# A change to a kernel

A Trainium2 kernel in Tile for eight cores. Each change is traced through the code before it is run; then its result is given, and at the end why.

## The inputs

From the reference program:

~~~python
D_MODEL = 2048
BATCH = 1
SEQ = 512
DEPTH = 1
CHUNK = 64
Q_BLOCK = 128
SB_HEAD_DIM = 64
SB_WIDTH = D_MODEL // 2
SB_HEADS = SB_WIDTH // SB_HEAD_DIM
CONV_GROUP_DIM = 64
CONV_WIDTH = D_MODEL // 4
CONV_GROUPS = CONV_WIDTH // CONV_GROUP_DIM
CONV_KERNEL = 31
SG_HEAD_DIM = 128
SG_WIDTH = D_MODEL // 4
SG_HEADS = SG_WIDTH // SG_HEAD_DIM
SG_CHUNK = 128
D_MIX = SB_WIDTH + CONV_WIDTH + SG_WIDTH
D_IN_PROJ = 3 * SB_WIDTH + 2 * CONV_WIDTH + 2 * SG_WIDTH
D_FF = ((8 * D_MODEL // 3 + 255) // 256) * 256
FFN_CONV_KERNEL = 3
EPS = 1e-6
kernel_name = 'hybrid_sb_conformer_sgmlp_block'
_first_inputs = setup_float32
_narrow_inputs = setup_float32
~~~

The reference program's inputs, by name, type and shape, before any split over the cores:

~~~text
x: bfloat16 [1, 512, 2048]
mix_norm: bfloat16 [1, 2048]
w_in: bfloat16 [1, 2048, 5120]
conv_w: bfloat16 [1, 31, 512]
conv_b: bfloat16 [1, 512]
conv_ln_g: bfloat16 [1, 512]
conv_ln_b: bfloat16 [1, 512]
sg_v_norm: bfloat16 [1, 512]
sg_w: bfloat16 [1, 4, 128, 128]
sg_b: bfloat16 [1, 4, 128]
merge_norm: bfloat16 [1, 2048]
w_out: bfloat16 [1, 2048, 2048]
ffn_norm: bfloat16 [1, 2048]
w_gate: bfloat16 [1, 2048, 5632]
w_up: bfloat16 [1, 2048, 5632]
ffn_conv_w: bfloat16 [1, 3, 5632]
ffn_conv_b: bfloat16 [1, 5632]
w_down: bfloat16 [1, 5632, 2048]
final_norm: bfloat16 [2048]
~~~

## The kernel

This version passes the check below. Parts that the changes do not touch are left out, as marked.

~~~python
from concourse import mybir
import concourse.bass as bass
from contextlib import ExitStack
BF = mybir.dt.bfloat16
F32 = mybir.dt.float32
F32R = mybir.dt.float32r
ACT = mybir.ActivationFunctionType
ALU = mybir.AluOpType
AX = mybir.AxisListType
ET = mybir.EngineType
EPS = 1e-6
KT = 16
CH = 256
PAD = 16
def input_shard_spec():
    a = ("core_a", "core_b", "hbm")
    return {
        "w_gate": (None, None, a),
        "w_up": (None, None, a),
        "w_down": (None, a, None),
        "w_out": (None, None, a),
        "ffn_norm": (None, a),
# ... lines 23 to 29 left out
class Merge:
    LAT = 0.17
    def __init__(self, banks=8):
        self.free = {}
        self.events = {}
        self.chains = []
        self.banks = banks
    def add(self, prio, gen):
        self.chains.append([prio, len(self.chains), gen, 0.0, None, None, None])
# ... lines 39 to 57 left out
        live = [c for c in self.chains if self._advance(c)]
# ... lines 59 to 98 left out
def kernel(tc, ins, outs):
    nc = tc.nc
    out = outs[0]
    V, S, T, G, SY = nc.vector, nc.scalar, nc.tensor, nc.gpsimd, nc.sync
    groups = [list(range(8))]
    S.preload_act_table_set("natural_log_exp_and_others")
    pid = nc.partition_id()
    head = pid // 2
    par = pid % 2
    with tc.sbuf_pool(name="cst", bufs=1) as cp, tc.sbuf_pool(name="wts", bufs=1) as wp, \
# ... lines 109 to 111 left out
        sa = stg.enter_context(tc.sbuf_pool(name="sa", bufs=1))
        late.enter_context(tc.manual_schedule(engines={ET.PE, ET.Activation, ET.DVE, ET.Pool, ET.SP}))
        def ps(name, dt=F32, n=512):
            return pp.tile([128, n], dt, name=name, tag="ps")
        x_in, w_in = ins["x"], ins["w_in"]
        xr = [sa.tile([128, 2048], BF, name=f"xrow{t}") for t in range(2)]
        xrow = xr * 2
        stg0 = sa.tile([16, 128], BF, name="stg0")
        stg1 = sa.tile([36, 64], BF, name="stg1")
        stg2 = sa.tile([4, 128], BF, name="stg2")
        stg3 = sa.tile([24, 128], BF, name="stg3")
        gv = cp.tile([128, 128], BF, name="gv")
        sgb = cp.tile([128, 128], BF, name="sgb")
        sgw = sa.tile([128, 128], BF, name="sgw")
        fg8 = sa.tile([8, 256], BF, name="fg8")
        r_cw, r_cb, r_lg, r_lb, r_mc, NR = 1, 0, 32, 33, 34, 35
        r_fn, r_ms, r_mg = 0, 2, 3
        G.memset(stg3[:], 0.0)
        def ld(out_, in_):
            SY.dma_start(out=out_, in_=in_)
        def ld_x(t):
            ld(xrow[t][:], x_in[0, 128 * t:128 * t + 128, :])
        def new_w(name):
            return sa.tile([128, KT, 128], BF, name=name)
        def ld_w(w, o, c, n):
            ld(w[:, :, o:o + n], w_in[0, :, bass.ds(c, n)].rearrange("(k p) c -> p k c", p=128))
        w_cv, w_q, w_k, w_u, w_v, w_vv = (new_w(f"w{i}") for i in range(6))
        fcw, fcb = ins["ffn_conv_w"], ins["ffn_conv_b"]
        ld_x(0)
        ld(stg0[:], ins["mix_norm"][0].rearrange("(k p) -> k p", p=128))
        ld(stg1[r_cw:r_cw + 31, :], ins["conv_w"][0])
        ld_x(1)
# ... lines 144 to 152 left out
        ld_w(w_k, 0, pid * 128 + 1024, 128)
        ld(stg2[r_fn:r_fn + 2, :], ins["ffn_norm"][0].rearrange("(k p) -> k p", p=128))
        ld(sgw[:], ins["sg_w"][0, bass.ds(head, 1), :, :].rearrange("o i j -> (o i) j"))
        ld_w(w_u, 0, head * 128 + 4096, 128)
        ld(gv[:], ins["sg_v_norm"][0:1, bass.ds(head * 128, 128)].to_broadcast([128, 128]))
        ld(sgb[:], ins["sg_b"][0, bass.ds(head, 1), :].to_broadcast([128, 128]))
        ld_w(w_v, 0, head * 128 + 4608, 128)
        recent = []
        def bulk(out_, in_):
            d = SY.dma_start(out=out_, in_=in_)
            if len(recent) >= 3:
                tc.add_manual_dep(d.ins, recent[-3].ins.name,
                                  mybir.DependencyInfo(mybir.DependencyClass.Sync, mybir.DependencyReason.DATA),
                                  reason="bound the bulk loads in flight")
            recent.append(d)
        xo = ap.tile([128, 4, 256], BF, name="xo")
        wo_a = wp.tile([128, 8, 256], BF, name="wo_a")
        wo_b = wp.tile([128, 4, 256], BF, name="wo_b")
        wo_c = wp.tile([128, 4, 256], BF, name="wo_c")
        wo = ins["w_out"]
        wg = [wp.tile([128, KT, n], BF, name=f"wg{i}") for i, n in enumerate((384, 320))]
        wu = [wp.tile([128, KT, n], BF, name=f"wu{i}") for i, n in enumerate((384, 320))]
        def loads():
            yield ("ev", "xp01", "xp11", "sq0", "sq1")
            ld_x(2)
            ld_w(w_vv, 0, pid * 128 + 2048, 128)
            for k in range(3):
                ld(stg3[5 * k:5 * k + 5, :], fcw[0, k, 0:640].rearrange("(j p) -> j p", p=128))
            ld_x(3)
            ld(stg3[15:18, 0:64], fcw[0, :, 640:704])
            ld(stg3[18:23, :], fcb[0, 0:640].rearrange("(j p) -> j p", p=128))
            bulk(xo[:], x_in[0, :, bass.ds(pid * 256, 256)].rearrange("(t p) c -> p t c", p=128))
            ld(stg3[23:24, 0:64], fcb[0:1, 640:704])
            ld(fg8[:], ins["final_norm"].rearrange("(b c) -> b c", c=256))
            bulk(wo_b[:], wo[0, 1024:1536, :].rearrange("(p f) c -> p f c", f=4))
            bulk(wo_c[:], wo[0, 1536:2048, :].rearrange("(k p) c -> p k c", p=128))
            bulk(wo_a[:], wo[0, 0:1024, :].rearrange("(k p) c -> p k c", p=128))
            for i, (c0, n) in enumerate(((0, 384), (384, 320))):
                for w, nm in ((wg, "w_gate"), (wu, "w_up")):
                    for q in range(4):
                        bulk(w[i][:, 4 * q:4 * q + 4, :],
                             ins[nm][0, 512 * q:512 * q + 512, c0:c0 + n].rearrange("(k p) c -> p k c", p=128))
            yield ("set", "loads")
        ident = cp.tile([128, 128], BF, name="ident")
        G.memset(ident[:], 1.0)
        G.affine_select(out=ident[:], in_=ident[:], pattern=[[-1, 128]], compare_op=ALU.is_equal, fill=0.0, base=0, channel_multiplier=1)
        identf = cp.tile([128, 128], F32, name="identf")
        neg = cp.tile([128, 128], BF, name="neg")
        G.memset(neg[:], 0.0)
        G.affine_select(out=neg[:], in_=neg[:], pattern=[[1, 128]], compare_op=ALU.is_gt, fill=-1e38, base=0, channel_multiplier=-1)
        trif = sa.tile([128, 128], F32, name="trif")
        G.memset(trif[:], -1.0)
        G.affine_select(out=trif[:], in_=trif[:], pattern=[[-1, 128]], compare_op=ALU.is_ge, fill=0.0, base=0, channel_multiplier=1)
        tri = cp.tile([128, 128], F32R, name="tri")
        negonef = sa.tile([128, 128], F32, name="negonef")
        G.memset(negonef[:], -1.0)
        negone = cp.tile([128, 128], F32R, name="negone")
        ones = cp.tile([128, 128], BF, name="ones")
        G.memset(ones[:], 1.0)
        j128 = cp.tile([128, 128], BF, name="j128")
        G.memset(j128[:], 1.0 / 128)
        bm = cp.tile([128, 128], BF, name="bm")
# ... lines 215 to 217 left out
        cbm = sa.tile([128, 128], F32, name="cbm")
        cmat = sa.tile([128, 64], F32, name="cmat")
        m8 = cp.tile([128, 128], F32, name="m8")
        G.memset(m8[:], 1.0)
        G.affine_select(out=m8[:], in_=m8[:], pattern=[[-8, 16], [0, 8]], compare_op=ALU.is_ge, fill=0.0, base=0, channel_multiplier=1)
        G.affine_select(out=m8[:], in_=m8[:], pattern=[[8, 16], [0, 8]], compare_op=ALU.is_ge, fill=0.0, base=7, channel_multiplier=-1)
        epsc = cp.tile([128, 1], F32, name="epsc")
        G.memset(epsc[:], EPS)
        zeroc = cp.tile([128, 1], F32, name="zeroc")
        G.memset(zeroc[:], 0.0)
        sel8 = cp.tile([8, 128], BF, name="sel8")
        G.memset(sel8[:], 1.0)
        G.affine_select(out=sel8[:], in_=sel8[:], pattern=[[0, 16], [1, 8]], compare_op=ALU.is_equal, fill=0.0, base=0, channel_multiplier=-1)
        sel16 = cp.tile([8, 128], BF, name="sel16")
        G.memset(sel16[:], 1.0)
        G.affine_select(out=sel16[:], in_=sel16[:], pattern=[[1, 8], [0, 16]], compare_op=ALU.is_equal, fill=0.0, base=0, channel_multiplier=-1)
        m16 = cp.tile([128, 8, 16], F32, name="m16")
        own = cp.tile([128, 8], F32, name="own")
        gT = cp.tile([128, 16], F32, name="gT")
        cc_ = cp.tile([128, 28], F32, name="cc_")
        rsc = [cp.tile([128, 2], F32, name=f"rsc{c}") for c in range(2)]
        rsu = [ap.tile([128, 128], F32, name=f"rsu{c}") for c in range(2)]
        sq4 = cp.tile([128, 8], F32, name="sq4")
        rsel = [cp.tile([128, 1], F32, name=f"rsel{c}") for c in range(2)]
        rsb = [ap.tile([128, CH], F32, name=f"rsb{c}") for c in range(2)]
        dC0 = ap.tile([128, 8, 516], BF, name="dC0")
        cv_ = cp.tile([128, 36], F32, name="cv_")
        coef = cp.tile([128, 32], F32, name="coef")
        toep = cp.tile([128, 32, 64], BF, name="toep")
        bcen = cp.tile([128, 1], F32, name="bcen")
        sgwT = cp.tile([128, 128], BF, name="sgwT")
        fg = cp.tile([128, 256], F32, name="fg")
        fg2 = cp.tile([128, 256], F32, name="fg2")
        hT = [sa.tile([128, KT, CH], BF, name=f"hT{c}") for c in range(2)]
        qT = [ap.tile([128, CH], BF, name=f"qT{c}") for c in range(2)]
        kT = [ap.tile([128, CH], BF, name=f"kT{c}") for c in range(2)]
        vv = [ap.tile([128, 2, 128], BF, name=f"vv{c}") for c in range(2)]
        ht = ap.tile([128, PAD + 256], BF, name="ht")
        G.memset(ht[:, 0:PAD], 0.0)
        pS = [ap.tile([128, CH], BF, name=f"pS{c}") for c in range(2)]
        pG = [ap.tile([128, 128], BF, name=f"pG{c}") for c in range(2)]
        pB = [ap.tile([64, CH], BF, name=f"pB{c}") for c in range(2)]
        dS = [ap.tile([128, 8, CH], BF, name=f"dS{c}") for c in range(2)]
        dG = [ap.tile([128, 8, 128], BF, name=f"dG{c}") for c in range(2)]
        dB = [ap.tile([128, 4, CH], BF, name=f"dB{c}") for c in range(2)]
        halo = [ap.tile([128, 6, 2], F32, name=f"halo{c}") for c in range(3)]
# ... lines 264 to 267 left out
        def open_cc(n, dests):
            nonlocal cc, sems
            if cstack[0] is not None:
                cstack[0].close()
            cstack[0] = ExitStack()
            cc = cstack[0].enter_context(tc.collective(replica_groups=groups, sems=n, shared_outs=dests))
            sems = list(cc.sems)
        def send(out_, src, **kw):
            s = sems.pop(0)
            inc = cc.remote_dma_broadcast_einops(out_, src, remote_sem=s, **kw)
            cc.wait_inc(s, inc, acquire=[out_])
        def rsqrt_(out_, in_, tmp, scale=1.0):
            S.activation(tmp, in_, ACT.Ln, bias=epsc[0:in_.shape[0]], scale=scale)
            S.activation(out_, tmp, ACT.Exp, scale=-0.5)
        def cpy(e, out_, in_, scale=None):
            if e == "A":
                S.activation(out_, in_, ACT.Copy, scale=1.0 if scale is None else scale)
            elif scale is None:
                V.tensor_copy(out_, in_)
            else:
                V.tensor_scalar(out_, in_, scale, None, ALU.mult)
        def mf(n):
            return n / 1950.0
        def mm(n):
            return n / 2400.0
        def col(r):
            return cc_[:, r:r + 1]
# ... lines 295 to 384 left out
        def rows(t, at):
            c = t // 2
            if t > 1:
                yield ("ev", "loads", f"sq{t - 1}")
            yield ("at", at)
            sq = sa.tile([128, 2048], BF, name="sq", tag="sq")
            if c == 0:
                yield ("A", 1.9)
                S.activation(sq[:], xrow[t][:], ACT.Square, accum_out=rsc[c][:, t % 2:t % 2 + 1])
            else:
                for i in range(4):
                    yield ("A", 0.55)
                    S.activation(sq[:, 512 * i:512 * i + 512], xrow[t][:, 512 * i:512 * i + 512], ACT.Square,
                                 accum_out=sq4[:, 4 * (t % 2) + i:4 * (t % 2) + i + 1])
                yield ("D", 0.1)
                V.tensor_reduce(rsc[c][:, t % 2:t % 2 + 1], sq4[:, 4 * (t % 2):4 * (t % 2) + 4], AX.X, ALU.add)
            yield ("set", f"sq{t}")
        def rsum(c):
            yield ("ev", f"sq{2 * c}", f"sq{2 * c + 1}")
            yield ("A", 0.4)
            rsqrt_(rsc[c][:], rsc[c][:], rsc[c][:], 1.0 / 2048)
            yield ("set", f"rsc{c}")
            yield ("D", 0.4)
            dg = tp.tile([128, CH], F32R, name="dg", tag="t1", bufs=4)
            for t in range(2):
                V.tensor_scalar(dg[:, 128 * t:128 * t + 128], identf[:], rsc[c][:, t:t + 1], -1.0, ALU.mult, ALU.mult)
            V.tensor_copy(rsel[c][:], rsc[c][:, bass.ds(par, 1)])
            yield ("P", 0.45, 1)
            p = ps("rsp")
            T.matmul(p[:, 0:CH], lhsT=negone[:], rhs=dg[:], start=True, stop=True)
            yield ("D", 0.36)
            V.tensor_copy(rsb[c][:], p[:, 0:CH])
            V.tensor_copy(rsu[c][:], rsb[c][:, bass.ds(par * 128, 128)])
            yield ("free", 1)
            yield ("set", f"rsb{c}")
        def xpose(t, at):
            c, cs = t // 2, slice(128 * (t % 2), 128 * (t % 2) + 128)
            yield ("ev", "gT", *(["loads"] if t > 1 else []))
            yield ("at", at)
            ks = []
            for b in range(2):
                yield ("P", 8 * mm(128) * (2 if c == 0 else 1), 1)
                p = ps("xps", BF, 1024)
                for kk in range(8):
                    T.transpose(p[:, kk * 128:kk * 128 + 128], xrow[t][:, (8 * b + kk) * 128:(8 * b + kk) * 128 + 128], ident[:])
                yield ("set", f"xp{t}{b}")
                ks.append(p)
            for b, o in ((0, 0), (0, 4), (1, 0), (1, 4)):
                p = ks[b]
                e = yield ("X", 1.04, 0.62)
                if e == "D":
                    V.tensor_tensor(hT[c][:, 8 * b + o:8 * b + o + 4, cs], p[:, 128 * o:128 * (o + 4)].rearrange("p (k t) -> p k t", k=4),
                                    gT[:, 8 * b + o:8 * b + o + 4].unsqueeze(2).to_broadcast([128, 4, 128]), ALU.mult)
                else:
                    for kk in range(o, o + 4):
                        S.activation(hT[c][:, 8 * b + kk, cs], p[:, kk * 128:kk * 128 + 128],
                                     ACT.Copy, scale=gT[:, 8 * b + kk:8 * b + kk + 1])
                if o:
                    yield ("free", 1)
                else:
                    yield ("lat", -0.9)
            yield ("lat", 0.2)
            yield ("set", f"hT{t}")
        def xsel(c):
            yield ("ev", f"hT{2 * c}", f"hT{2 * c + 1}")
            yield ("D", 0.6)
            xs = sa.tile([128, KT, 128], BF, name="xs", tag="xs")
            xs_t[c] = xs
            V.tensor_copy(xs[:], hT[c][:, :, bass.ds(par * 128, 128)])
            yield ("set", f"xs{c}")
        xs_t = {}
        def acc(p, w, lhs, rhs, n, first=True):
            for k4 in range(0, KT, 4):
                yield ("P", 4 * mm(n)) if k4 else ("P", 4 * mm(n), 1 if first else 0)
                if k4 == 0 and first:
                    p.append(ps(w))
                for k in range(k4, k4 + 4):
                    T.matmul(p[0][:, 0:n] if first else p[0][:, 128:128 + n],
                             lhsT=lhs(k), rhs=rhs(k), start=k == 0, stop=k == KT - 1)
        def proj(c, w, name):
            p = []
            yield from acc(p, name, lambda k: w[:, k, :], lambda k: hT[c][:, k, :], CH)
            return p[0]
        def qkv(c, at):
            yield ("ev", f"hT{2 * c}", f"hT{2 * c + 1}")
            yield ("at", at)
            p = yield from proj(c, w_q, "qps")
            yield ("set", f"pq{c}")
            yield ("ev", f"rsb{c}")
            yield ("D", 0.42)
            V.scalar_tensor_tensor(qT[c][:], p[:, 0:CH], 0.125, rsb[c][:], ALU.mult, ALU.mult)
            yield ("free", 1)
            yield ("set", f"q{c}")
        def kproj(c, at):
            yield ("ev", f"hT{2 * c}", f"hT{2 * c + 1}")
            yield ("at", at)
            p = yield from proj(c, w_k, "kps")
            yield ("set", f"pk{c}")
            yield ("ev", f"rsb{c}")
            yield ("D", 0.36)
            V.tensor_tensor(kT[c][:], p[:, 0:CH], rsb[c][:], ALU.mult)
            yield ("free", 1)
            yield ("set", f"k{c}")
        def vproj(c, at):
            yield ("ev", f"hT{2 * c}", f"hT{2 * c + 1}")
            yield ("ev", "loads")
            yield ("at", at)
            p = []
            yield from acc(p, "vvps", lambda k: hT[c][:, k, 0:128], lambda k: w_vv[:, k, :], 128)
            yield from acc(p, "", lambda k: hT[c][:, k, 128:256], lambda k: w_vv[:, k, :], 128, False)
            yield ("set", f"pv{c}")
            for t in range(2):
                e = yield ("X", 0.26, 0.22)
                cpy(e, vv[c][:, t, :], p[0][:, 128 * t:128 * t + 128], rsc[c][:, t:t + 1])
            yield ("free", 1)
            yield ("set", f"v{c}")
        def att_head(c, h, st):
# ... lines 502 to 523 left out
            for b, blk in enumerate(banks):
                o = tot[b]
                yield ("D", 0.12 + o / 960)
                e1 = tp.tile([128, 512], F32, name="e1", tag="e1", bufs=6)
# ... lines 528 to 535 left out
            for b, blk in enumerate(banks):
                o = tot[b]
                yield ("D", 0.12 + o / 960)
                spt = tp.tile([128, 512], F32R, name="spt", tag="e1", bufs=6)
# ... lines 540 to 554 left out
            for b, blk in enumerate(banks):
                o = tot[b]
                yield ("A", 0.16 + o / 1400)
                w_ = tp.tile([128, 512], BF, name="w_", tag="w_", bufs=4)
# ... lines 559 to 572 left out
        def att_tail(c, st):
            yield ("ev", f"av{c}0", f"av{c}1", "cc")
            ops = st["ops"]
            yield ("A", 0.36)
            sq = tp.tile([128, CH], BF, name="asq", tag="sqb", bufs=3)
            S.activation(sq[:], ops[:, 0:CH], ACT.Square)
            yield ("P", mm(CH) + 0.1, 1)
            mps = ps("mps")
            T.matmul(mps[:, 0:CH], lhsT=bm[:], rhs=sq[:], start=True, stop=True)
            rs = tp.tile([128, CH], F32, name="ars", tag="t1", bufs=4)
            yield ("A", 0.75)
            rsqrt_(rs[:], mps[:, 0:CH], rs[:])
            yield ("D", 0.42)
            V.scalar_tensor_tensor(pS[c][:], ops[:, 0:CH], col(r_ms), rs[:], ALU.mult, ALU.mult)
            yield ("free", 2)
            yield ("set", f"pS{c}")
        def conv(c, at):
            yield ("ev", f"hT{2 * c}", f"hT{2 * c + 1}")
# ... lines 591 to 593 left out
            yield ("ev", f"rsb{c}")
            yield ("D", 0.56)
            e = tp.tile([64, CH], F32, name="ce", tag="t1", bufs=4)
            V.tensor_tensor(e[:], p[64:128, 0:CH], rsb[c][64:128, :], ALU.mult)
            V.tensor_scalar(e[:], e[:], -40.0, None, ALU.max)
# ... lines 599 to 603 left out
            V.tensor_tensor(e[:], e[:], rsb[c][0:64, :], ALU.mult)
# ... lines 605 to 617 left out
            sq = tp.tile([128, 128], BF, name="csq", tag="csq")
# ... lines 619 to 623 left out
            rs = tp.tile([128, 128], F32, name="crs", tag="crs")
# ... lines 625 to 627 left out
            yn = tp.tile([128, 128], F32, name="cyn", tag="cyn")
            V.scalar_tensor_tensor(yn[:], y[:, 0:128], bcen[:], rs[:], ALU.add, ALU.mult)
            V.tensor_scalar(yn[:], yn[:], cv_[:, r_lg:r_lg + 1], cv_[:, r_lb:r_lb + 1], ALU.mult, ALU.add)
            e2 = tp.tile([128, 128], F32, name="ce2", tag="ce2")
# ... lines 632 to 640 left out
            sq2 = tp.tile([128, 128], BF, name="csq2", tag="csq")
# ... lines 642 to 646 left out
            rs2 = tp.tile([128, 128], F32, name="crs2", tag="crs")
# ... lines 648 to 654 left out
        def sgu(c, at):
            yield ("ev", f"hT{2 * c}", f"hT{2 * c + 1}")
# ... lines 657 to 664 left out
            yield ("ev", f"rsb{c}")
            x = tp.tile([128, CH], F32, name="gx", tag="t1", bufs=4)
            g = tp.tile([128, CH], F32, name="gg", tag="gg", bufs=1)
            e = tp.tile([128, CH], F32, name="ge", tag="t1", bufs=4)
            yield ("D", 0.6)
            V.tensor_tensor(x[:, 0:128], p[:, 0:128], rsu[c][:], ALU.mult)
            V.tensor_scalar(x[:, 128:256], p[:, 128:256], rsel[c][:, 0:1], None, ALU.mult)
            yield ("free", 1)
            yield ("A", 0.36)
            S.activation(g[:], x[:], ACT.Square)
            yield ("D", 0.75)
            V.tensor_scalar(g[:], g[:], 0.044715, 1.0, ALU.mult, ALU.add)
            V.tensor_tensor(g[:], g[:], x[:], ALU.mult)
# ... lines 678 to 683 left out
            V.tensor_tensor(g[:], e[:], x[:], ALU.mult)
            yield ("A", 0.7)
            sq = tp.tile([128, 128], BF, name="gsq", tag="gsq")
            ss = tp.tile([128, 2], F32, name="gss", tag="gss")
# ... lines 688 to 690 left out
            vn = tp.tile([128, 128], BF, name="vn", tag="vn")
# ... lines 692 to 697 left out
            y = tp.tile([128, 128], F32, name="gy", tag="gy")
# ... lines 699 to 702 left out
            sq2 = tp.tile([128, 128], BF, name="gsq2", tag="gsq")
# ... lines 704 to 708 left out
            rs = tp.tile([128, 128], F32, name="grs", tag="crs")
# ... lines 710 to 715 left out
        late_t = {"dC": [dC0], "pC": [ap.tile([128, 516], BF, name=f"pC{c}") for c in range(2)],
                  "x1t": [ap.tile([128, 256], F32, name=f"x1t{t}") for t in range(4)],
                  "rs2b": rsb}
        def switch():
            yield ("ev", "pq1", "pk1", "pv1", "pc1", "pu1", "loads")
            stg.close()
            sb = late.enter_context(tc.sbuf_pool(name="sb", bufs=1, reuse_waits="tile"))
            L = late_t
            L["act"] = [sb.tile([128, 6, CH], BF, name=f"act{c}") for c in range(2)]
            L["dR"] = [sb.tile([128, 8, 256], BF, name=f"dR{t}")[:] for t in range(2)] + [d[:] for d in dS]
            L["dO"] = [sb.tile([128, 8, 256], BF, name=f"dO{t}")[:] for t in range(2)]
            L["dO"] += [dC0[:, :, 256 * t:256 * t + 256] for t in range(2)]
            L["dC"].append(sb.tile([128, 8, 516], BF, name="dC1"))
            L["wgu"] = sb.tile([128, KT, 128], BF, name="wgu")
            L["pt"] = [sb.tile([128, 2048], BF, name=f"pt{t}") for t in range(2)] * 2
            L["wd"] = [sb.tile([128, 2048], BF, name=f"wd{j}") for j in range(6)]
            G.memset(L["wd"][5][64:128, :], 0.0)
            for c in range(2):
                G.memset(L["act"][c][64:128, 5, :], 0.0)
            for j in range(6):
                n = 128 if j < 5 else 64
                bulk(L["wd"][j][0:n, :], ins["w_down"][0, 128 * j:128 * j + n, :])
            yield ("set", "sb")
        def comm():
            open_cc(7, [d[:] for d in dB + dG + dS + [dC0]])
            yield ("set", "cc1")
            yield ("ev", "sb", *[f"tx_{k}{c}" for k in ("conv", "sg", "pS") for c in range(2)], "tx_pC0")
            open_cc(1, [late_t["dC"][1][:]])
            yield ("set", "cc2")
            yield ("ev", "tx_pC1", "up05", "wo11")
            open_cc(8, [dC0[:]] + late_t["dR"] + late_t["dO"][:2])
            yield ("set", "cc3")
        def sender(k, kind, c):
            yield ("ev", f"cc{k}", f"{kind}{c}")
            yield ("G", 0.1)
            tx(kind, c)
            yield ("set", f"tx_{kind}{c}")
        def tx(kind, c):
            if kind == "conv":
                send(dB[c][:], pB[c][:], repeat="R (a b) t -> S (R a) b t", sizes={"b": 4})
            elif kind == "sg":
                send(dG[c][:], pG[c][:], repeat="R p f -> S p R f")
            elif kind == "pS":
                send(dS[c][:], pS[c][:], repeat="R p f -> S p R f")
            elif kind == "pC":
                send(late_t["dC"][c][:], late_t["pC"][c][:], repeat="R p f -> S p R f")
            elif kind == "pt3":
                if c == 0:
                    shared.append(sems.pop(0))
                shared.append(cc.remote_dma_broadcast_einops(
                    late_t["dR"][3][32 * c:32 * c + 32, :, :],
                    late_t["pt"][3][:, 512 * c:512 * c + 512].rearrange("p (b c) -> p b c", c=256),
                    remote_sem=shared[0], rearrange="R (S t) b c -> S (b t) R c", sizes={"b": 2}))
                if c == 3:
                    cc.wait_inc(shared[0], sum(shared[1:]), acquire=[late_t["dR"][3]])
            elif kind == "po" and c == 3:
                send(late_t["dO"][c], po_t[c][:], repeat="R (b t) c -> S (t b) R c", sizes={"b": 8})
            elif kind == "pt":
                send(late_t["dR"][c], late_t["pt"][c][:].rearrange("p (b c) -> p b c", c=256),
                     rearrange="R (S t) b c -> S (t b) R c")
            else:
                send(late_t["dO"][c], po_t[c][:], repeat="R p c -> S p R c")
        x1f_t, po_t, fps, shared = {}, {}, {}, []
        def wout(c):
            L = late_t
# ... lines 781 to 807 left out
            for m in range(2):
                yield ("A", 0.36)
                sq = tp.tile([128, CH], BF, name="wsq", tag="sqb", bufs=3)
# ... lines 811 to 821 left out
            V.tensor_copy(L["pC"][c][:, 512:514], sp[:, 0:2])
            V.tensor_tensor(L["pC"][c][:, 514:516], sp[:, 0:2], L["pC"][c][:, 512:514], ALU.subtract)
            yield ("free", 1)
            yield ("set", f"pC{c}")
            for m in range(2):
                e = yield ("X", 0.36, 0.36)
                f = tp.tile([128, CH], F32, name="x1f", tag="t1", bufs=4)
# ... lines 829 to 840 left out
        def scale(c):
            L = late_t
            yield ("ev", f"tx_pC{c}")
            yield ("lat", 4.8)
            ss = tp.tile([128, 2], F32, name="fss", tag="fss")
# ... lines 846 to 850 left out
            dg = tp.tile([128, CH], F32R, name="dg", tag="t1", bufs=4)
# ... lines 852 to 854 left out
            p = ps("rsp")
            T.matmul(p[:, 0:CH], lhsT=negone[:], rhs=dg[:], start=True, stop=True)
            yield ("D", 0.36)
            V.tensor_copy(L["rs2b"][c][:], p[:, 0:CH])
            yield ("free", 1)
            yield ("set", f"rs2b{c}")
        def wslice(w, j):
            return w[j // 3], 128 * (j % 3)
        def wgu():
            yield ("ev", "sb")
            yield ("at", 58.0)
            for o, w in ((0, wg), (64, wu)):
                yield ("D", 0.6)
                V.tensor_copy(late_t["wgu"][:, :, o:o + 64], w[1][:, :, 256:320])
            yield ("set", "wgu")
        def up_pe(c):
            L = late_t
            yield ("ev", f"tx_pC{c}")
            yield ("lat", 4.6)
            def hk(k):
                return L["dC"][c][:, k // 2, 256 * (k % 2):256 * (k % 2) + 256]
# ... lines 876 to 893 left out
        def up_post(c):
            L = late_t
            yield ("ev", f"rs2b{c}", "cf", "sb")
            for j in range(6):
# ... lines 898 to 904 left out
                gs = tp.tile([128, 2 + CH], F32, name="gs", tag="gs", bufs=3)
# ... lines 906 to 910 left out
                cv = tp.tile([128, CH], F32, name="cv", tag="cv", bufs=2)
# ... lines 912 to 916 left out
                u = tp.tile([128, CH], F32, name="fu", tag="fu", bufs=2)
# ... lines 918 to 935 left out
        def down(t):
            L = late_t
# ... lines 938 to 955 left out
        def down_post(t):
            L = late_t
# ... lines 958 to 976 left out
        def final(t):
            L = late_t
            yield ("ev", f"tx_pt{t}" if t < 3 else "tx_pt33")
            yield ("lat", 3.5 if t < 3 else 2.6)
            if t < 3:
                p = tp.tile([128, 256], F32, name="rsum", tag="fu", bufs=2)
                for i in range(0, 256, 64):
                    yield ("D", 0.6)
                    V.tensor_reduce(p[:, i:i + 64], L["dR"][t][:, :, i:i + 64].rearrange("p r c -> p c r"), AX.X, ALU.add)
# ... lines 986 to 991 left out
            sq = tp.tile([128, 256], BF, name="osq", tag="sqb", bufs=3)
            ss = tp.tile([128, 2], F32, name="oss", tag="oss")
# ... lines 994 to 1000 left out
            po = tp.tile([128, 256], BF, name="po", tag="po")
# ... lines 1002 to 1013 left out
        mg = Merge()
        mg.add(0, prep())
        for t in range(4):
            mg.add(4 + 10 * (t // 2), rows(t, (4.0, 5.6, 22.4, 26.8)[t]))
            mg.add(2 + 10 * (t // 2), xpose(t, (4.2, 5.9, 22.8, 27.2)[t]))
        for c in range(2):
            st = {}
            pr = 3 + 10 * c
            mg.add(pr - 1, rsum(c))
            mg.add(pr - 1, xsel(c))
            mg.add(pr, conv(c, 9.4))
            mg.add(pr, qkv(c, 12.3))
            mg.add(pr, kproj(c, 15.2))
            mg.add(pr, sgu(c, 21.0))
            mg.add(pr, vproj(c, 25.5))
# ... lines 1029 to 1032 left out
        for k, kind, cs in ((1, "conv", (0, 1)), (1, "sg", (0, 1)), (1, "pS", (0, 1)), (1, "pC", (0,)), (2, "pC", (1,)),
# ... lines 1034 to 1053 left out
~~~

## The check

Each version is built for the chip and then run in the instruction-level simulator with its race detector on. The run must end, and the outputs must be finite and agree with the reference within bounds. A version can fail by a data race, a semaphore race, a deadlock, NaN or inf, wrong values, a read of memory that it has not written, or a refusal by the build. The simulator fills memory that was never written with NaN and refuses most reads of bytes that still belong to an earlier tile. Tile gives a tile its slot at its first write; tiles of one tag take their slots in the order in which the code first writes them, while other ready work may be reordered; a deadlock over slots is found when the kernel is built. The race detector takes semaphore waits and drains, with what follows from them, as order. Queue order serves between TensorE's matmuls and transposes, except in the row-tile case below; on another engine it does not order a compute instruction's write after an earlier compute instruction's read, whatever the distance. It also counts as data races, when nothing orders them, two engines on one PSUM bank and 32-partition quadrant, reads included; two matmuls from different row tiles of one tiling mode into one bank and quadrant; and two Pool instructions in which different Q7 cores both read or both write the same 16 partitions, the cores being counted from each operand's start partition. A wait on an engine's compute instruction covers its earlier compute instructions. Most reads of SBUF or PSUM bytes last written under another tensor's name are refused, padding included.

## Change 1, to the kernel above

~~~diff
--- before.py
+++ after.py
@@ -114,8 +114,7 @@
         def ps(name, dt=F32, n=512):
             return pp.tile([128, n], dt, name=name, tag="ps")
         x_in, w_in = ins["x"], ins["w_in"]
-        xr = [sa.tile([128, 2048], BF, name=f"xrow{t}") for t in range(2)]
-        xrow = xr * 2
+        xown = sa.tile([128, 1024], BF, name="xown")
         stg0 = sa.tile([16, 128], BF, name="stg0")
         stg1 = sa.tile([36, 64], BF, name="stg1")
         stg2 = sa.tile([4, 128], BF, name="stg2")
@@ -128,19 +127,17 @@
         r_fn, r_ms, r_mg = 0, 2, 3
         G.memset(stg3[:], 0.0)
         def ld(out_, in_):
-            SY.dma_start(out=out_, in_=in_)
-        def ld_x(t):
-            ld(xrow[t][:], x_in[0, 128 * t:128 * t + 128, :])
+            return SY.dma_start(out=out_, in_=in_)
         def new_w(name):
             return sa.tile([128, KT, 128], BF, name=name)
         def ld_w(w, o, c, n):
-            ld(w[:, :, o:o + n], w_in[0, :, bass.ds(c, n)].rearrange("(k p) c -> p k c", p=128))
+            return ld(w[:, :, o:o + n], w_in[0, :, bass.ds(c, n)].rearrange("(k p) c -> p k c", p=128))
         w_cv, w_q, w_k, w_u, w_v, w_vv = (new_w(f"w{i}") for i in range(6))
         fcw, fcb = ins["ffn_conv_w"], ins["ffn_conv_b"]
-        ld_x(0)
         ld(stg0[:], ins["mix_norm"][0].rearrange("(k p) -> k p", p=128))
+        for c in range(2):
+            ld(xown[64 * c:64 * c + 64, :], x_in[0, bass.ds(pid * 32 + 256 * c, 32), :].rearrange("t (h c) -> (t h) c", h=2))
         ld(stg1[r_cw:r_cw + 31, :], ins["conv_w"][0])
-        ld_x(1)
         ld(stg1[r_cb:r_cb + 1, :], ins["conv_b"][0:1, :])
         ld(stg1[r_lg:r_lg + 1, :], ins["conv_ln_g"][0:1, :])
         ld_w(w_cv, 0, pid * 64 + 3072, 64)
@@ -150,13 +147,6 @@
         ld_w(w_q, 0, pid * 128, 128)
         ld(stg2[r_ms:r_ms + 1, :], ins["merge_norm"][0:1, bass.ds(pid * 128, 128)])
         ld(stg2[r_mg:r_mg + 1, :], ins["merge_norm"][0:1, bass.ds(head * 128 + 1536, 128)])
-        ld_w(w_k, 0, pid * 128 + 1024, 128)
-        ld(stg2[r_fn:r_fn + 2, :], ins["ffn_norm"][0].rearrange("(k p) -> k p", p=128))
-        ld(sgw[:], ins["sg_w"][0, bass.ds(head, 1), :, :].rearrange("o i j -> (o i) j"))
-        ld_w(w_u, 0, head * 128 + 4096, 128)
-        ld(gv[:], ins["sg_v_norm"][0:1, bass.ds(head * 128, 128)].to_broadcast([128, 128]))
-        ld(sgb[:], ins["sg_b"][0, bass.ds(head, 1), :].to_broadcast([128, 128]))
-        ld_w(w_v, 0, head * 128 + 4608, 128)
         recent = []
         def bulk(out_, in_):
             d = SY.dma_start(out=out_, in_=in_)
@@ -173,12 +163,20 @@
         wg = [wp.tile([128, KT, n], BF, name=f"wg{i}") for i, n in enumerate((384, 320))]
         wu = [wp.tile([128, KT, n], BF, name=f"wu{i}") for i, n in enumerate((384, 320))]
         def loads():
-            yield ("ev", "xp01", "xp11", "sq0", "sq1")
-            ld_x(2)
+            yield ("ev", "hs1")
+            d = ld_w(w_k, 0, pid * 128 + 1024, 128)
+            tc.add_manual_dep(d.ins, hsent[-1].ins.name,
+                              mybir.DependencyInfo(mybir.DependencyClass.Sync, mybir.DependencyReason.DATA),
+                              reason="the exchange of h goes first")
+            ld(stg2[r_fn:r_fn + 2, :], ins["ffn_norm"][0].rearrange("(k p) -> k p", p=128))
+            ld(sgw[:], ins["sg_w"][0, bass.ds(head, 1), :, :].rearrange("o i j -> (o i) j"))
+            ld_w(w_u, 0, head * 128 + 4096, 128)
+            ld(gv[:], ins["sg_v_norm"][0:1, bass.ds(head * 128, 128)].to_broadcast([128, 128]))
+            ld(sgb[:], ins["sg_b"][0, bass.ds(head, 1), :].to_broadcast([128, 128]))
+            ld_w(w_v, 0, head * 128 + 4608, 128)
             ld_w(w_vv, 0, pid * 128 + 2048, 128)
             for k in range(3):
                 ld(stg3[5 * k:5 * k + 5, :], fcw[0, k, 0:640].rearrange("(j p) -> j p", p=128))
-            ld_x(3)
             ld(stg3[15:18, 0:64], fcw[0, :, 640:704])
             ld(stg3[18:23, :], fcb[0, 0:640].rearrange("(j p) -> j p", p=128))
             bulk(xo[:], x_in[0, :, bass.ds(pid * 256, 256)].rearrange("(t p) c -> p t c", p=128))
@@ -197,6 +195,10 @@
         G.memset(ident[:], 1.0)
         G.affine_select(out=ident[:], in_=ident[:], pattern=[[-1, 128]], compare_op=ALU.is_equal, fill=0.0, base=0, channel_multiplier=1)
         identf = cp.tile([128, 128], F32, name="identf")
+        m2c = sa.tile([128, 128], F32, name="m2c")
+        G.memset(m2c[:], 1.0)
+        G.affine_select(out=m2c[:], in_=m2c[:], pattern=[[-2, 64], [0, 2]], compare_op=ALU.is_ge, fill=0.0, base=0, channel_multiplier=1)
+        G.affine_select(out=m2c[:], in_=m2c[:], pattern=[[2, 64], [0, 2]], compare_op=ALU.is_ge, fill=0.0, base=1, channel_multiplier=-1)
         neg = cp.tile([128, 128], BF, name="neg")
         G.memset(neg[:], 0.0)
         G.affine_select(out=neg[:], in_=neg[:], pattern=[[1, 128]], compare_op=ALU.is_gt, fill=-1e38, base=0, channel_multiplier=-1)
@@ -235,11 +237,10 @@
         own = cp.tile([128, 8], F32, name="own")
         gT = cp.tile([128, 16], F32, name="gT")
         cc_ = cp.tile([128, 28], F32, name="cc_")
-        rsc = [cp.tile([128, 2], F32, name=f"rsc{c}") for c in range(2)]
-        rsu = [ap.tile([128, 128], F32, name=f"rsu{c}") for c in range(2)]
-        sq4 = cp.tile([128, 8], F32, name="sq4")
-        rsel = [cp.tile([128, 1], F32, name=f"rsel{c}") for c in range(2)]
-        rsb = [ap.tile([128, CH], F32, name=f"rsb{c}") for c in range(2)]
+        rsx = cp.tile([128, 2], F32, name="rsx")
+        rs2b = [ap.tile([128, CH], F32, name=f"rs2b{c}") for c in range(2)]
+        hs = [sa.tile([128, 512], BF, name=f"hs{c}") for c in range(2)]
+        hsent = []
         dC0 = ap.tile([128, 8, 516], BF, name="dC0")
         cv_ = cp.tile([128, 36], F32, name="cv_")
         coef = cp.tile([128, 32], F32, name="coef")
@@ -248,7 +249,8 @@
         sgwT = cp.tile([128, 128], BF, name="sgwT")
         fg = cp.tile([128, 256], F32, name="fg")
         fg2 = cp.tile([128, 256], F32, name="fg2")
-        hT = [sa.tile([128, KT, CH], BF, name=f"hT{c}") for c in range(2)]
+        hTs = [ap.tile([128, 8, 512], BF, name=f"hT{c}") for c in range(2)]
+        hT = [h[:].rearrange("p r (k t) -> p r k t", k=KT) for h in hTs]
         qT = [ap.tile([128, CH], BF, name=f"qT{c}") for c in range(2)]
         kT = [ap.tile([128, CH], BF, name=f"kT{c}") for c in range(2)]
         vv = [ap.tile([128, 2, 128], BF, name=f"vv{c}") for c in range(2)]
@@ -382,75 +384,42 @@
                 yield ("D", 0.15)
                 V.tensor_scalar(dB[b // 4][:, b % 4, :], late_t["x1t"][3][:], own[:, b:b + 1], None, ALU.mult)
             yield ("set", "x1full")
-        def rows(t, at):
-            c = t // 2
-            if t > 1:
-                yield ("ev", "loads", f"sq{t - 1}")
-            yield ("at", at)
-            sq = sa.tile([128, 2048], BF, name="sq", tag="sq")
-            if c == 0:
-                yield ("A", 1.9)
-                S.activation(sq[:], xrow[t][:], ACT.Square, accum_out=rsc[c][:, t % 2:t % 2 + 1])
-            else:
-                for i in range(4):
-                    yield ("A", 0.55)
-                    S.activation(sq[:, 512 * i:512 * i + 512], xrow[t][:, 512 * i:512 * i + 512], ACT.Square,
-                                 accum_out=sq4[:, 4 * (t % 2) + i:4 * (t % 2) + i + 1])
-                yield ("D", 0.1)
-                V.tensor_reduce(rsc[c][:, t % 2:t % 2 + 1], sq4[:, 4 * (t % 2):4 * (t % 2) + 4], AX.X, ALU.add)
-            yield ("set", f"sq{t}")
-        def rsum(c):
-            yield ("ev", f"sq{2 * c}", f"sq{2 * c + 1}")
+        def xnorm():
+            yield ("at", 3.5)
+            yield ("A", 1.0)
+            xn = sa.tile([128, 1024], BF, name="xn")
+            S.activation(xn[:], xown[:], ACT.Square, accum_out=rsx[:, 0:1])
+            yield ("P", 0.1, 1)
+            p = ps("xsp")
+            T.matmul(p[:, 0:1], lhsT=m2c[:], rhs=rsx[:, 0:1], start=True, stop=True)
             yield ("A", 0.4)
-            rsqrt_(rsc[c][:], rsc[c][:], rsc[c][:], 1.0 / 2048)
-            yield ("set", f"rsc{c}")
-            yield ("D", 0.4)
-            dg = tp.tile([128, CH], F32R, name="dg", tag="t1", bufs=4)
-            for t in range(2):
-                V.tensor_scalar(dg[:, 128 * t:128 * t + 128], identf[:], rsc[c][:, t:t + 1], -1.0, ALU.mult, ALU.mult)
-            V.tensor_copy(rsel[c][:], rsc[c][:, bass.ds(par, 1)])
-            yield ("P", 0.45, 1)
-            p = ps("rsp")
-            T.matmul(p[:, 0:CH], lhsT=negone[:], rhs=dg[:], start=True, stop=True)
-            yield ("D", 0.36)
-            V.tensor_copy(rsb[c][:], p[:, 0:CH])
-            V.tensor_copy(rsu[c][:], rsb[c][:, bass.ds(par * 128, 128)])
-            yield ("free", 1)
-            yield ("set", f"rsb{c}")
-        def xpose(t, at):
-            c, cs = t // 2, slice(128 * (t % 2), 128 * (t % 2) + 128)
-            yield ("ev", "gT", *(["loads"] if t > 1 else []))
-            yield ("at", at)
-            ks = []
-            for b in range(2):
-                yield ("P", 8 * mm(128) * (2 if c == 0 else 1), 1)
-                p = ps("xps", BF, 1024)
-                for kk in range(8):
-                    T.transpose(p[:, kk * 128:kk * 128 + 128], xrow[t][:, (8 * b + kk) * 128:(8 * b + kk) * 128 + 128], ident[:])
-                yield ("set", f"xp{t}{b}")
-                ks.append(p)
-            for b, o in ((0, 0), (0, 4), (1, 0), (1, 4)):
-                p = ks[b]
-                e = yield ("X", 1.04, 0.62)
-                if e == "D":
-                    V.tensor_tensor(hT[c][:, 8 * b + o:8 * b + o + 4, cs], p[:, 128 * o:128 * (o + 4)].rearrange("p (k t) -> p k t", k=4),
-                                    gT[:, 8 * b + o:8 * b + o + 4].unsqueeze(2).to_broadcast([128, 4, 128]), ALU.mult)
-                else:
-                    for kk in range(o, o + 4):
-                        S.activation(hT[c][:, 8 * b + kk, cs], p[:, kk * 128:kk * 128 + 128],
-                                     ACT.Copy, scale=gT[:, 8 * b + kk:8 * b + kk + 1])
-                if o:
-                    yield ("free", 1)
-                else:
-                    yield ("lat", -0.9)
-            yield ("lat", 0.2)
-            yield ("set", f"hT{t}")
-        def xsel(c):
-            yield ("ev", f"hT{2 * c}", f"hT{2 * c + 1}")
+            rsqrt_(rsx[:, 1:2], p[:, 0:1], rsx[:, 0:1], 1.0 / 2048)
+            yield ("free", 1)
+            yield ("D", 0.6)
+            V.tensor_scalar(xn[:], xown[:], rsx[:, 1:2], None, ALU.mult)
+            yield ("ev", "gT")
+            yield ("P", 1.0, 1)
+            p = ps("xps", BF, 1024)
+            for j in range(8):
+                T.transpose(p[:, 128 * j:128 * j + 128], xn[:, 128 * j:128 * j + 128], ident[:])
+            pv = p[:].rearrange("p (j c t h) -> p j c t h", j=8, c=2, h=2)
+            for c in range(2):
+                for h in range(2):
+                    yield ("D", 0.38)
+                    hsent.append(V.tensor_tensor(hs[c][:, 256 * h:256 * h + 256].rearrange("p (j t) -> p j t", j=8), pv[:, :, c, :, h],
+                                                 gT[:, 8 * h:8 * h + 8].unsqueeze(2).to_broadcast([128, 8, 32]), ALU.mult))
+                yield ("set", f"hs{c}")
+            yield ("free", 1)
+        def harrive(c):
+            yield ("ev", f"tx_hs{c}")
+            yield ("at", (12.4, 15.7)[c])
+            yield ("set", f"hT{c}")
+            if c:
+                yield ("ev", "pu0")
             yield ("D", 0.6)
             xs = sa.tile([128, KT, 128], BF, name="xs", tag="xs")
             xs_t[c] = xs
-            V.tensor_copy(xs[:], hT[c][:, :, bass.ds(par * 128, 128)])
+            V.tensor_copy(xs[:].rearrange("p k (r t) -> p r k t", r=4), hT[c][:, bass.ds(par * 4, 4), :, :])
             yield ("set", f"xs{c}")
         xs_t = {}
         def acc(p, w, lhs, rhs, n, first=True):
@@ -463,39 +432,42 @@
                              lhsT=lhs(k), rhs=rhs(k), start=k == 0, stop=k == KT - 1)
         def proj(c, w, name):
             p = []
-            yield from acc(p, name, lambda k: w[:, k, :], lambda k: hT[c][:, k, :], CH)
+            yield from acc(p, name, lambda k: w[:, k, :], lambda k: hT[c][:, :, k, :], CH)
             return p[0]
         def qkv(c, at):
-            yield ("ev", f"hT{2 * c}", f"hT{2 * c + 1}")
+            yield ("ev", f"hT{c}")
             yield ("at", at)
             p = yield from proj(c, w_q, "qps")
             yield ("set", f"pq{c}")
-            yield ("ev", f"rsb{c}")
-            yield ("D", 0.42)
-            V.scalar_tensor_tensor(qT[c][:], p[:, 0:CH], 0.125, rsb[c][:], ALU.mult, ALU.mult)
+            e = yield ("X", 0.36, 0.36)
+            cpy(e, qT[c][:], p[:, 0:CH], 0.125)
             yield ("free", 1)
             yield ("set", f"q{c}")
         def kproj(c, at):
-            yield ("ev", f"hT{2 * c}", f"hT{2 * c + 1}")
+            yield ("ev", f"hT{c}")
             yield ("at", at)
             p = yield from proj(c, w_k, "kps")
             yield ("set", f"pk{c}")
-            yield ("ev", f"rsb{c}")
-            yield ("D", 0.36)
-            V.tensor_tensor(kT[c][:], p[:, 0:CH], rsb[c][:], ALU.mult)
+            e = yield ("X", 0.36, 0.36)
+            cpy(e, kT[c][:], p[:, 0:CH])
             yield ("free", 1)
             yield ("set", f"k{c}")
         def vproj(c, at):
-            yield ("ev", f"hT{2 * c}", f"hT{2 * c + 1}")
+            yield ("ev", f"hT{c}")
             yield ("ev", "loads")
             yield ("at", at)
-            p = []
-            yield from acc(p, "vvps", lambda k: hT[c][:, k, 0:128], lambda k: w_vv[:, k, :], 128)
-            yield from acc(p, "", lambda k: hT[c][:, k, 128:256], lambda k: w_vv[:, k, :], 128, False)
+            p = yield from proj(c, w_vv, "vvps")
             yield ("set", f"pv{c}")
+            e = yield ("X", 0.36, 0.36)
+            vT = tp.tile([128, CH], BF, name="vT", tag="sqb", bufs=3)
+            cpy(e, vT[:], p[:, 0:CH])
+            yield ("free", 1)
+            yield ("P", 0.2, 1)
+            p = ps("vtps", BF, 1024)
             for t in range(2):
-                e = yield ("X", 0.26, 0.22)
-                cpy(e, vv[c][:, t, :], p[0][:, 128 * t:128 * t + 128], rsc[c][:, t:t + 1])
+                T.transpose(p[:, 128 * t:128 * t + 128], vT[:, 128 * t:128 * t + 128], ident[:])
+            e = yield ("X", 0.36, 0.36)
+            cpy(e, vv[c][:].rearrange("p t d -> p (t d)"), p[:, 0:256])
             yield ("free", 1)
             yield ("set", f"v{c}")
         def att_head(c, h, st):
@@ -587,21 +559,18 @@
             yield ("free", 2)
             yield ("set", f"pS{c}")
         def conv(c, at):
-            yield ("ev", f"hT{2 * c}", f"hT{2 * c + 1}")
+            yield ("ev", f"hT{c}")
             yield ("at", at)
             p = yield from proj(c, w_cv, "cps")
             yield ("set", f"pc{c}")
-            yield ("ev", f"rsb{c}")
-            yield ("D", 0.56)
+            yield ("D", 0.36)
             e = tp.tile([64, CH], F32, name="ce", tag="t1", bufs=4)
-            V.tensor_tensor(e[:], p[64:128, 0:CH], rsb[c][64:128, :], ALU.mult)
-            V.tensor_scalar(e[:], e[:], -40.0, None, ALU.max)
+            V.tensor_scalar(e[:], p[64:128, 0:CH], -40.0, None, ALU.max)
             yield ("A", 1.0)
             S.activation(e[:], e[:], ACT.Exp, scale=-1.0)
             S.activation(e[:], e[:], ACT.Ln, bias=1.0)
             S.activation(e[:], e[:], ACT.Exp, scale=-1.0)
             yield ("D", 0.6)
-            V.tensor_tensor(e[:], e[:], rsb[c][0:64, :], ALU.mult)
             for o in range(2):
                 V.tensor_tensor(ht[64 * o:64 * o + 64, PAD + 128 * c:PAD + 128 * c + 128],
                                 p[0:64, o:CH:2], e[:, o::2], ALU.mult)
@@ -653,7 +622,7 @@
             yield ("free", 1)
             yield ("set", f"conv{c}")
         def sgu(c, at):
-            yield ("ev", f"hT{2 * c}", f"hT{2 * c + 1}")
+            yield ("ev", f"hT{c}")
             yield ("at", at)
             yield ("ev", f"xs{c}")
             xs = xs_t[c]
@@ -662,26 +631,22 @@
             yield from acc(p, "", lambda k: xs[:, k, :], lambda k: w_v[:, k, :], 128, False)
             p = p[0]
             yield ("set", f"pu{c}")
-            yield ("ev", f"rsb{c}")
-            x = tp.tile([128, CH], F32, name="gx", tag="t1", bufs=4)
-            g = tp.tile([128, CH], F32, name="gg", tag="gg", bufs=1)
+            x = p[:, 0:CH]
+            g = tp.tile([128, CH], F32, name="gg", tag="gg", bufs=2)
             e = tp.tile([128, CH], F32, name="ge", tag="t1", bufs=4)
-            yield ("D", 0.6)
-            V.tensor_tensor(x[:, 0:128], p[:, 0:128], rsu[c][:], ALU.mult)
-            V.tensor_scalar(x[:, 128:256], p[:, 128:256], rsel[c][:, 0:1], None, ALU.mult)
-            yield ("free", 1)
             yield ("A", 0.36)
-            S.activation(g[:], x[:], ACT.Square)
+            S.activation(g[:], x, ACT.Square)
             yield ("D", 0.75)
             V.tensor_scalar(g[:], g[:], 0.044715, 1.0, ALU.mult, ALU.add)
-            V.tensor_tensor(g[:], g[:], x[:], ALU.mult)
+            V.tensor_tensor(g[:], g[:], x, ALU.mult)
             V.tensor_scalar(g[:], g[:], -25.0, None, ALU.max)
             yield ("A", 1.0)
             S.activation(e[:], g[:], ACT.Exp, scale=-1.5957691216057308)
             S.activation(e[:], e[:], ACT.Ln, bias=1.0)
             S.activation(e[:], e[:], ACT.Exp, scale=-1.0)
             yield ("D", 0.34)
-            V.tensor_tensor(g[:], e[:], x[:], ALU.mult)
+            V.tensor_tensor(g[:], e[:], x, ALU.mult)
+            yield ("free", 1)
             yield ("A", 0.7)
             sq = tp.tile([128, 128], BF, name="gsq", tag="gsq")
             ss = tp.tile([128, 2], F32, name="gss", tag="gss")
@@ -715,15 +680,15 @@
             yield ("set", f"sg{c}")
         late_t = {"dC": [dC0], "pC": [ap.tile([128, 516], BF, name=f"pC{c}") for c in range(2)],
                   "x1t": [ap.tile([128, 256], F32, name=f"x1t{t}") for t in range(4)],
-                  "rs2b": rsb}
+                  "rs2b": rs2b}
         def switch():
             yield ("ev", "pq1", "pk1", "pv1", "pc1", "pu1", "loads")
             stg.close()
             sb = late.enter_context(tc.sbuf_pool(name="sb", bufs=1, reuse_waits="tile"))
             L = late_t
             L["act"] = [sb.tile([128, 6, CH], BF, name=f"act{c}") for c in range(2)]
-            L["dR"] = [sb.tile([128, 8, 256], BF, name=f"dR{t}")[:] for t in range(2)] + [d[:] for d in dS]
-            L["dO"] = [sb.tile([128, 8, 256], BF, name=f"dO{t}")[:] for t in range(2)]
+            L["dR"] = [hTs[0][:, :, 256 * t:256 * t + 256] for t in range(2)] + [d[:] for d in dS]
+            L["dO"] = [hTs[1][:, :, 256 * t:256 * t + 256] for t in range(2)]
             L["dO"] += [dC0[:, :, 256 * t:256 * t + 256] for t in range(2)]
             L["dC"].append(sb.tile([128, 8, 516], BF, name="dC1"))
             L["wgu"] = sb.tile([128, KT, 128], BF, name="wgu")
@@ -737,13 +702,13 @@
                 bulk(L["wd"][j][0:n, :], ins["w_down"][0, 128 * j:128 * j + n, :])
             yield ("set", "sb")
         def comm():
-            open_cc(7, [d[:] for d in dB + dG + dS + [dC0]])
+            open_cc(9, [d[:] for d in hTs + dB + dG + dS + [dC0]])
             yield ("set", "cc1")
-            yield ("ev", "sb", *[f"tx_{k}{c}" for k in ("conv", "sg", "pS") for c in range(2)], "tx_pC0")
+            yield ("ev", "sb", *[f"tx_{k}{c}" for k in ("hs", "conv", "sg", "pS") for c in range(2)], "tx_pC0")
             open_cc(1, [late_t["dC"][1][:]])
             yield ("set", "cc2")
             yield ("ev", "tx_pC1", "up05", "wo11")
-            open_cc(8, [dC0[:]] + late_t["dR"] + late_t["dO"][:2])
+            open_cc(8, [dC0[:]] + [d[:] for d in hTs + dS])
             yield ("set", "cc3")
         def sender(k, kind, c):
             yield ("ev", f"cc{k}", f"{kind}{c}")
@@ -751,7 +716,9 @@
             tx(kind, c)
             yield ("set", f"tx_{kind}{c}")
         def tx(kind, c):
-            if kind == "conv":
+            if kind == "hs":
+                send(hTs[c][:], hs[c][:], repeat="R p f -> S p R f")
+            elif kind == "conv":
                 send(dB[c][:], pB[c][:], repeat="R (a b) t -> S (R a) b t", sizes={"b": 4})
             elif kind == "sg":
                 send(dG[c][:], pG[c][:], repeat="R p f -> S p R f")
@@ -1013,24 +980,21 @@
             yield ("set", f"st{t}")
         mg = Merge()
         mg.add(0, prep())
-        for t in range(4):
-            mg.add(4 + 10 * (t // 2), rows(t, (4.0, 5.6, 22.4, 26.8)[t]))
-            mg.add(2 + 10 * (t // 2), xpose(t, (4.2, 5.9, 22.8, 27.2)[t]))
+        mg.add(0, xnorm())
         for c in range(2):
             st = {}
             pr = 3 + 10 * c
-            mg.add(pr - 1, rsum(c))
-            mg.add(pr - 1, xsel(c))
+            mg.add(pr - 1, harrive(c))
             mg.add(pr, conv(c, 9.4))
             mg.add(pr, qkv(c, 12.3))
-            mg.add(pr, kproj(c, 15.2))
-            mg.add(pr, sgu(c, 21.0))
-            mg.add(pr, vproj(c, 25.5))
+            mg.add(pr, kproj(c, 17.8))
+            mg.add(pr, sgu(c, 23.8))
+            mg.add(pr, vproj(c, 26.8))
             for h in range(2):
                 mg.add(pr, att_head(c, h, st))
             mg.add(pr, att_tail(c, st))
         mg.add(0, comm())
-        for k, kind, cs in ((1, "conv", (0, 1)), (1, "sg", (0, 1)), (1, "pS", (0, 1)), (1, "pC", (0,)), (2, "pC", (1,)),
+        for k, kind, cs in ((1, "hs", (0, 1)), (1, "conv", (0, 1)), (1, "sg", (0, 1)), (1, "pS", (0, 1)), (1, "pC", (0,)), (2, "pC", (1,)),
                             (3, "pt", (0, 1, 2)), (3, "pt3", range(4)), (3, "po", range(4))):
             for c in cs:
                 mg.add(0, sender(k, kind, c))
~~~

### Trace

1. Inventory in the diff's order.
   - `xr`/`xrow` give way to `xown` [128, 1024] BF; `ld` and `ld_w` return the DMA; `ld_x` goes.
   - `w_k`, the `r_fn` rows of `stg2`, `sgw`, `w_u`, `gv`, `sgb` and `w_v` load inside `loads()`, after event `hs1`, with a manual dependency on `hsent[-1]`.
   - `m2c` is new. `rsc`, `rsu`, `rsel`, `rsb`, `sq4` go; `rsx`, `rs2b`, `hs`, `hsent` come.
   - `hT` becomes a view of `hTs` [128, 8, 512] in `ap`.
   - `rows`, `rsum`, `xpose`, `xsel` become `xnorm` and `harrive`.
   - `qkv`, `kproj`, `vproj`, `conv`, `sgu` lose the rsqrt scaling; `vproj` adds `vT` (tag `sqb`); `gg` gets bufs=2.
   - `dR[0:2]` and `dO[0:2]` alias `hTs`; the first collective has 9 semaphores; the `hs` sends are new.

2. Own rows. `x_in[0, bass.ds(pid * 32 + 256 * c, 32), :]` with `(t h)` puts token t, half h on partition 64c+2t+h. For c=0, t=0 that is partitions 0 and 1; for c=1, t=31 it is 126 and 127. All 128 partitions are written before `xnorm` reads them.

3. Does `m2c` sum the right pairs? The conditions are p-2i >= 0 and 2i+1-p >= 0, so column 2i+b has ones at rows 2i and 2i+1. Output partition m gets the sum of its pair, which is the whole 2048-feature row, and `1.0 / 2048` follows. The matmul is fp32 on both sides, N=1, into PSUM. `rsqrt_` uses `rsx[:, 0:1]` as scratch while the matmul also read it; ACT's Ln reads the matmul's output, so that write comes after. Closed.

4. Transpose and packing. Block j puts feature 1024h+128j+q at partition q, column 128j+64c+2t+h. `"p (j c t h)"` with j=8, c=2, h=2 leaves t=32 and covers 1024 bf16 columns, one 2 KiB bank. `pv[:, :, c, :, h]` is [128, 8, 32], one PSUM input read at bf16 step 2, a legal read for VectorE (the Trainium skill's PSUM page allows any dtype at element alignment). It lands at 256h+32j+t = 32k+t with k=8h+j, and `gT[:, 8h:8h+8]` holds the same k. First write h=0, j=0 at column 0; last h=1, j=7, t=31 at 511.

5. Exchange. `repeat="R p f -> S p R f"` writes rank r's 512 columns into `hTs[c][:, r, :]`, the form already used for `pS`. `hT[c][:, :, k, :]` is then [128, 8, 32], tokens 32r+t in order, 256 columns, matching `p[:, 0:CH]`. `xs` takes ranks 4·par to 4·par+3, which are tokens 128·par to 128·par+127, and its destination view has r step 32 and k step 128. The copy has three free dims. Correct.

6. Are the readers ordered after arrival? `send` calls `cc.wait_inc(s, inc, acquire=[out_])` on `hTs[c][:]`; `harrive` waits for `tx_hs{c}` before setting `hT{c}`, and every projection waits for that event. The readers are therefore traced after the acquire, and the view names the same tensor. Closed.

7. Semaphore count. The first collective sends hs 2, conv 2, sg 2, pS 2, pC0 1: nine. The third sends pt 3, pt3 1, po 4: eight. Each `pop(0)` has a semaphore, and `comm` waits for both `tx_hs` events before reopening.

8. Can late arrivals overwrite live `hTs`? `dR[0:2]` and `dO[0:2]` reuse `hTs`. The third collective opens after `tx_pC1`, which needs the second one, opened after `sb`; `sb` needs `pq1`, `pk1`, `pv1`, `pc1`, `pu1`. Chunk 0's projections run earlier on the in-order PE queue, and `pu1` implies the `xs` copy was read. The shared outs name `hTs` and `dS` whole, so remote cores are held until these buffers are given up. No overlap on these lines.

9. `xs` has one slot. Would the second write wait for a reader traced later? `harrive(1)` yields `("ev", "pu0")`, set after the last chunk-0 read of `xs`. That line closes it.

10. `vproj`. Stationary `w_vv[:, k, :]` gives channels on partitions and 256 tokens in columns; `vT` is bf16, transposed twice with `ident` into a bf16 bank at columns 0 and 128, so `vv[c][token, t, d]` is as before. Bank accounting takes one, frees one, takes one, frees one. `sqb` has three slots; `vT`'s only readers are transposes that need just a bank, so no cycle appears.

11. `sgu` and `conv`. `x` is now the PSUM slice: each VectorE instruction that reads it has one PSUM input and `g` or `e` from SBUF, within the limit of one PSUM tensor input. The Merge `free` follows the last printed use. In `conv`, `p[64:128]` is a lone input into `e` at partition 0, then `p[0:64]` times `e`. Dropping the scaling is right since h is already normalised, and `gg` with two slots only relaxes order.

12. The moved loads. Is anything read before its new load? `w_k`, `w_u` and `w_v` are read by `kproj` and `sgu`, which wait for `hT{c}`, hence `tx_hs{c}`. Chunk 0 needs only `tx_hs0`, while the loads are traced after `hs1`. `hs1` follows `hs0` by two 0.38 DVE steps, and `hT0` is held to `at` 12.4, with `kproj` at 17.8, so the loads come first. The manual dependency points at a DVE write that needs only `xown`, `stg0` and constants on printed lines, so SP does not wait on itself there.

13. `stg2`'s `r_fn` rows, `sgw` and `sgb` may be read by `prep`, which is left out and unchanged. If it transposes them before `hs1`, it reads memory not yet loaded. The printed lines do not settle it; `cc_` with 28 columns (4 of `stg2`, 24 of `stg3`) leaves room for a late read, as `stg3` was already loaded in `loads()`.

14. Space. After the switch, `ap` gains 16 KiB for `hTs` and loses 1 KiB of `rsu`, `gg` adds 1 KiB, and `sb` loses 16 KiB of `dR` and `dO`, so the sum is level. Before it, `sa` loses `xr`, `hT` and half of `sq`, more than `ap` gains. `hs`, in `sa`, is last read by sends traced before `stg.close()`.

15. Weighing. No printed line yields a certain fault. The riskiest new access is the remote write into `hTs`, closed by `acquire=[out_]` and the `tx_hs` events; its reuse as `dR` and `dO` is closed by the `sb` chain. The remaining doubt is `prep`'s unseen order against the moved loads. The forecast is a pass.

Verdict before the run: it passes the check (chance of passing: 66 in 100).

### Result

The version passed the check.

## Why change 1 passed

A near version deadlocked:

~~~text
concourse.bass_interp.DeadlockException: Deadlock detected!
Tile xs_410 (needed by I-411, InstTensorCopy from kernel.py::420) is waiting for a slot of tag 'xs' (without tag= or offset=, a tile's tag is its name) of pool 'sa' (bufs=1); all of that tag's slots are held by xs_356.
If the tiles on a line above must be live at the same time, raise bufs= for their tag or give some of them another tag.
Core 0, ins I-423, InstTensorCopy from kernel.py::343 deadlocked waiting for instruction I-411, InstTensorCopy from kernel.py::420 to start in instruction I-423
[cut]
~~~

From that version to this one:

~~~diff
--- before.py
+++ after.py
@@ -415,4 +415,6 @@
             yield ("at", (12.4, 15.7)[c])
             yield ("set", f"hT{c}")
+            if c:
+                yield ("ev", "pu0")
             yield ("D", 0.6)
             xs = sa.tile([128, KT, 128], BF, name="xs", tag="xs")
~~~

The place most likely to break is the single slot of `xs`: `xs = sa.tile([128, KT, 128], BF, name="xs", tag="xs")` in pool `sa` with bufs=1, written once per chunk by `harrive`. Tile gives a slot at first write, so the second `xs` needs every reader of the first to be done. Those readers are the matmuls of `sgu(0)`.

The near version lacked only `if c: yield ("ev", "pu0")`. Its message says tile `xs_410` waits for a slot of tag `xs` held by `xs_356`, and that I-423 waits for I-411 to start. Without that event no printed line held the second copy back until `sgu(0)` had emitted its matmuls: `harrive(1)` is due at 15.7 and `sgu(0)` at 23.8. The copy then waited for its slot, and I-423 waited for the copy. That this never resolved shows that the first tile's readers in turn needed work behind the copy; the part of the message shown does not say which work.

In this version `pu0` is set in `sgu` after both `acc` passes that read `xs`, so the second copy is emitted after them and waits for nothing behind itself. The rule on slots comes from the message and Tile's build check.

The other large risk, remote writes into `hTs`, is held by `cc.wait_inc(s, inc, acquire=[out_])`: it executes nothing itself, but this core's later accesses of `hTs[c]` wait for the count.

On a chip. No chip run of this version is shown, and a pass in the simulator leaves that open.

The trace in hindsight. The forecast was right. Step 9 decided it: it named the one slot and closed it with `("ev", "pu0")`, the very line the near version lacks.

Step 6 ends at the right line: the hold is that of the acquired buffer, and the event only makes the readers come after the `wait_inc` in the code.

False: step 8, "`pu1` implies the `xs` copy was read". That event is set when the matmuls are emitted; it orders the code, not their completion. The `sb` chain of steps 8 and 15 likewise orders only the code.

Step 13 rested on `prep`, which is left out; the pass settles that doubt for the simulator. Step 12's order of `hs1` before `kproj` leaned on `at` times, with the Merge scheduler only partly printed; the pass settles that too.

To carry over. When a bufs=1 tile is rewritten per chunk in a hand-merged schedule, check that the second first-write is emitted only after all readers of the first tile, here by an event set after those readers.
